# A change to a kernel

A Trainium2 kernel in Tile. Each change is traced through the code before it is run; then its result is given, and at the end why.

## The inputs

From the reference program:

~~~python
D_MODEL = 1024
BATCH = 1
SEQ = 1024
DEPTH = 1
HEAD_DIM = 64
D_MIX = D_MODEL
DIFF_HEADS = (3 * D_MIX) // (8 * HEAD_DIM)
DIFF_DV = HEAD_DIM
DIFF_DK = HEAD_DIM // 2
DSA_HEADS = (3 * D_MIX) // (8 * HEAD_DIM)
DSA_DH = HEAD_DIM
DSA_LATENT = 2 * HEAD_DIM
N_IDX_HEADS = 8
D_IDX = 64
DSA_TOPK_MAX = 256
RET_HEADS = D_MIX // HEAD_DIM - DIFF_HEADS - DSA_HEADS
RET_DK = HEAD_DIM
RET_DV = HEAD_DIM
RET_CHUNK = 128
Q_BLOCK = 128
ROPE_BASE = 10000.0
NORM_EPS = 1e-6
NEG = -1e30
IDX_SCALE = (N_IDX_HEADS ** -0.5) * (D_IDX ** -0.5)
IN_SIZES = (
    DIFF_HEADS * 2 * DIFF_DK,
    DIFF_HEADS * 2 * DIFF_DK,
    DIFF_HEADS * DIFF_DV,
    DSA_HEADS * DSA_DH,
    DSA_LATENT,
    N_IDX_HEADS * D_IDX,
    D_IDX,
    N_IDX_HEADS,
    RET_HEADS * RET_DK,
    RET_HEADS * RET_DK,
    RET_HEADS * RET_DV,
    D_MIX,
)
IN_COLS = sum(IN_SIZES)
kernel_name = "hymba_style_diff_dsa_retention_trunk"
_drawn_inputs = setup_inputs
def setup_inputs(seed: int = 0) -> dict:
    key = jax.random.key(seed)
    ks = jax.random.split(key, 11)
    f32 = jnp.float32
    x = jax.random.normal(ks[0], (BATCH, SEQ, D_MODEL), f32)
    attn_norm = 1.0 + 0.02 * jax.random.normal(ks[1], (DEPTH, D_MODEL), f32)
    w_in = jax.random.normal(ks[2], (DEPTH, D_MODEL, IN_COLS), f32) * D_MODEL ** -0.5
    diff_lambda = 0.1 * jax.random.normal(ks[3], (DEPTH, 4, DIFF_DK), f32)
    diff_norm = 1.0 + 0.02 * jax.random.normal(ks[4], (DEPTH, DIFF_DV), f32)
    kv_norm = 1.0 + 0.02 * jax.random.normal(ks[5], (DEPTH, DSA_LATENT), f32)
    w_uk = jax.random.normal(ks[6], (DEPTH, DSA_HEADS, DSA_DH, DSA_LATENT), f32) * DSA_LATENT ** -0.5
    w_uv = jax.random.normal(ks[7], (DEPTH, DSA_HEADS, DSA_LATENT, DSA_DH), f32) * DSA_LATENT ** -0.5
    ret_norm = 1.0 + 0.02 * jax.random.normal(ks[8], (DEPTH, RET_DV), f32)
    w_out = jax.random.normal(ks[9], (DEPTH, D_MIX, D_MODEL), f32) * (D_MIX ** -0.5) * (2 * DEPTH) ** -0.5
    final_norm = 1.0 + 0.02 * jax.random.normal(ks[10], (D_MODEL,), f32)
    return {"x": x, "attn_norm": attn_norm, "w_in": w_in, "diff_lambda": diff_lambda,
            "diff_norm": diff_norm, "kv_norm": kv_norm, "w_uk": w_uk, "w_uv": w_uv,
            "ret_norm": ret_norm, "w_out": w_out, "final_norm": final_norm}
def setup_inputs(seed=0):
    import zlib
    import numpy as np
    out = dict(_drawn_inputs(seed))
    spreads = {}
    factors = {'attn_norm': 4.254,
     'diff_lambda': 3.831,
     'diff_norm': 8.0,
     'kv_norm': 8.0,
     'ret_norm': 8.0,
     'final_norm': 2.922}
    for name, (base, spread) in spreads.items():
        noise = np.random.default_rng([zlib.crc32(name.encode()), seed]).standard_normal(out[name].shape)
        drawn = base * np.exp(spread * noise) if base else spread * noise
        out[name] = __import__('jax').numpy.asarray(drawn.astype(out[name].dtype))
    for name, factor in factors.items():
        out[name] = (out[name] * factor).astype(out[name].dtype)
    return out
~~~

## The kernel

This version passes the check below. Parts that the changes do not touch are left out, as marked.

~~~python
import math
from contextlib import ExitStack
import numpy as np
import concourse.bass as bass
import concourse.tile as tile
from concourse import mybir
from concourse.masks import make_identity
F = mybir.dt.float32
FR = mybir.dt.float32r
BF = mybir.dt.bfloat16
I32 = mybir.dt.int32
AF = mybir.ActivationFunctionType
OP = mybir.AluOpType
PSUM = bass.MemoryType.PSUM
S = 1024
D = 1024
NB = 8
KC = 8
TOPK = 256
NEG = -1e30
EPS = 1e-6
LAM_INIT = 0.8 - 0.6 * math.exp(-0.3 * 0)
# ... lines 23 to 29 stand in the diff
    trig = np.concatenate([np.cos(ang.astype(np.float64)), np.sin(ang.astype(np.float64))], 1)
    lg = np.log(1.0 - 2.0 ** (-5.0 - np.arange(4.0)))
    p = np.arange(S, dtype=np.float64)[:, None] + 1.0
    decay = np.concatenate([np.exp(p * lg), np.exp(-p * lg) * 64 ** -0.5], 1)
    return trig.astype(np.float32), decay.astype(np.float32)
def interleave(*streams):
    live = [[g, float(total), 0.0] for g, total in streams]
    while live:
        s = min(live, key=lambda v: v[2] / v[1])
        try:
            s[2] += next(s[0])
        except StopIteration:
            live.remove(s)
def drain(*gens):
    for g in gens:
        for _ in g:
            pass
class Trunk:
    def __init__(self, ctx, tc, ins, out):
        self.tc, self.nc = tc, tc.nc
# ... lines 50 to 61 stand in the diff
        return self.ps.tile([128, 1024], F, name=self.name("pS"), tag="S", bufs=2)
    def pB(self, shape=(128, 512)):
        return self.ps.tile(list(shape), F, name=self.name("pB"), tag="B", bufs=4)
    def cp(self, eng, out, in_):
        if eng == "a":
            self.nc.scalar.activation(out, in_, AF.Copy)
        elif eng == "v":
            self.nc.vector.tensor_copy(out, in_)
        else:
            self.nc.gpsimd.tensor_scalar(out, in_, 1.0, 0.0, op0=OP.mult, op1=OP.add)
    def split(self, hi, lo, src, e1="a", e2="v"):
        self.cp(e1, hi, src)
        (self.nc.vector if e2 == "v" else self.nc.gpsimd).tensor_tensor(lo, src, hi.bitcast(F), OP.subtract)
    def mv(self, out, in_):
        self.nc.sync.dma_start(out.bitcast(F), in_.bitcast(F))
    def mm3(self, ps, wh, wl, xh, xl, start, stop):
        mm = self.nc.tensor.matmul
        mm(ps, wh, xh, start=start, stop=False)
        mm(ps, wh, xl, start=False, stop=False)
        mm(ps, wl, xh, start=False, stop=stop)
    def setup(self):
        nc, i = self.nc, self.i
        nc.scalar.preload_act_table_set("natural_log_exp_and_others")
        self.ident = self.const("ident", [128, 128])
        make_identity(nc, self.ident)
        self.gb = self.slot("gb", [128, 1024])
        nc.scalar.dma_start(self.gb, bass.AP(tensor=i["attn_norm"].tensor, offset=i["attn_norm"].offset,
                                             ap=[[0, 128], [1, 1024]]))
# ... lines 90 to 97 left out
        self.cb = self.const("cb", [128, 1024], BF)
        nc.gpsimd.memset(self.cb, 0.0)
        nc.gpsimd.affine_select(out=self.cb[:, 896:], in_=self.cb[:, 896:], compare_op=OP.is_ge, fill=NEG,
                                base=0, pattern=[[-1, 128]], channel_multiplier=1)
        self.ct = self.const("ct", [128, 128])
        nc.gpsimd.memset(self.ct, 1.0)
        nc.gpsimd.affine_select(out=self.ct, in_=self.ct, compare_op=OP.is_ge, fill=0.0,
                                base=0, pattern=[[1, 128]], channel_multiplier=-1)
# ... lines 106 to 111 left out
    def setup_late(self):
        nc, i = self.nc, self.i
        self.g2 = {}
# ... lines 115 to 123 left out
        nc.gpsimd.dma_start(dl, bass.AP(tensor=i["diff_lambda"].tensor, offset=i["diff_lambda"].offset,
                                        ap=[[0, 128], [32, 4], [1, 32]]))
        pr = self.slot("pr", [128, 2, 32])
        nc.vector.tensor_tensor(pr, dl[:, 0:4:2, :], dl[:, 1:4:2, :], OP.mult)
        e = self.const("lam2", [128, 2])
        nc.vector.tensor_reduce(e, pr, axis=mybir.AxisListType.X, op=OP.add)
        nc.scalar.activation(e, e, AF.Exp)
        self.nlam = self.const("nlam", [128, 1])
        nc.vector.tensor_tensor(self.nlam, e[:, 1:2], e[:, 0:1], OP.subtract)
        nc.vector.tensor_scalar(self.nlam, self.nlam, -LAM_INIT, None, op0=OP.add)
        m1 = self.sb.tile([128, NB, 72], F, name="trigdec", tag="m1")
# ... lines 135 to 137 left out
    def rstd_small(self, ss, scale, tag):
        nc = self.nc
        w = ss.shape[1]
        t = self.sb.tile([128, 4, w], F, name=self.name("rs"), tag=tag, bufs=2)
        v, r, q, z = (t[:, j] for j in range(4))
        nc.vector.tensor_scalar(v, ss, scale, EPS, op0=OP.mult, op1=OP.add)
        nc.scalar.activation(r, v, AF.Ln)
        nc.scalar.activation(r, r, AF.Exp, scale=-0.5)
        nc.vector.tensor_tensor(q, r, r, OP.mult)
        nc.vector.tensor_tensor(q, q, v, OP.mult)
        nc.vector.tensor_scalar(q, q, -0.5, 1.5, op0=OP.mult, op1=OP.add)
        nc.vector.tensor_tensor(z, r, q, OP.mult)
        return z
# ... lines 151 to 157 stand in the diff
        nc.vector.scalar_tensor_tensor(xt, xt, r, self.gb, op0=OP.mult, op1=OP.mult)
    def prep_b(self, b):
        nc = self.nc
        xt = self.x.pop(b)
        p = self.pS()
        for k in range(KC):
            nc.tensor.transpose(p[:, k * 128:(k + 1) * 128], xt[:, k * 128:(k + 1) * 128], self.ident)
        pv = p.rearrange("p (k s) -> p k s", k=KC)
        sl = slice(b * 128, (b + 1) * 128)
        self.split(self.uh[:, :, sl], self.ul[:, :, sl], pv)
    def wload(self, c0, w):
# ... lines 169 to 171 left out
        for k0 in range(0, KC, kk):
            raw = self.slot("wr", [128, kk, w])
            nc.sync.dma_start(raw, self.i["w_in"][0, k0 * 128:(k0 + kk) * 128, c0:c0 + w].rearrange(
                "(k p) c -> p k c", p=128))
            raws.append(raw)
        return raws, kk, w
    def wsplit(self, ld):
        raws, kk, w = ld
        hs, ls = [], []
        for raw in raws:
            h = self.slot("wh", [128, kk, w], FR)
            l = self.slot("wl", [128, kk, w], FR)
            self.split(h, l, raw, "g", "g")
# ... lines 185 to 208 stand in the diff
        def load(n):
            if n < N and n not in raw:
                raw[n] = self.wload(units[n][1], units[n][2])
        def split(n):
            if n < N and n not in w:
                load(n)
                w[n] = self.wsplit(raw[n])
        split(0)
        load(1)
        split(1)
# ... lines 219 to 228 stand in the diff
            kind, c0, width, evac, label = units[n]
            w.pop(n - 1, None)
            split(n)
            if kind == "b":
                for half in range(2):
                    if half == 0:
# ... lines 235 to 254 stand in the diff
            sl = slice(half * 512, half * 512 + 512)
            self.split(h[:, sl], l[:, sl], ps)
        return h, l, evac
    def lazy(self, make, key, done=None):
        box = {}
        def evac(half, ps):
# ... lines 261 to 264 left out
            if half == 1 and done:
                done()
        return evac
    def idx_key(self):
        nc = self.nc
        self.kkh, self.kkl = self.slot("kkh", [128, S], FR), self.slot("kkl", [128, S], FR)
        self.iwt = self.slot("iwt", [128, S])
        self.iw = self.const("iw", [128, NB, 8])
        def evac(half, ps):
# ... lines 274 to 294 left out
    def idx_scores(self, t, q2):
# ... lines 296 to 305 left out
        for a in range(2):
            h = 2 * t + a
            for b in range(NB - 1, 1, -1):
# ... lines 309 to 318 left out
                if h == 0:
                    nc.vector.tensor_scalar(acc, rel, iw, None, op0=OP.mult)
                else:
                    nc.vector.scalar_tensor_tensor(acc, rel, iw, acc, op0=OP.mult, op1=OP.add)
                if h == 7:
                    nc.vector.tensor_tensor(acc[:, n - 128:], acc[:, n - 128:], self.cb[:, 896:], OP.add)
                yield n / 1024 * 1.2
    def topk(self):
        nc = self.nc
# ... lines 328 to 334 stand in the diff
            nc.vector.memset(thr[:, j:j + 1], float(nv[b] - 2 * TOPK + 1))
        def count(b, t, op, cnt):
            nc.vector.tensor_scalar(jv[:, :nv[b]], sc[b], t, 0.0, op0=op, op1=OP.add, accum_out=cnt)
        for key, grp in (("d", gd), ("a", ga)):
            c = self.const("tk_c" + key, [128, len(grp)], I32)
            m = self.const("tk_m" + key, [128, len(grp)], I32)
            cnt = self.const("tk_n" + key, [128, len(grp)])
            st[key] = (c, m, cnt)
            for j, b in enumerate(grp):
                count(b, 0.0, OP.is_ge, cnt[:, j:j + 1])
            nc.vector.tensor_scalar(m, cnt, float(TOPK), -1.0, op0=OP.is_lt, op1=OP.mult)
            nc.vector.tensor_scalar(c, m, 1 << 30, None, op0=OP.bitwise_xor)
            yield 2.4
        for bit in range(30, -1, -1):
            nxt = (1 << bit) >> 1
            c, m, cnt = st["a"]
# ... lines 351 to 354 left out
            c, m, cnt = st["d"]
            for j, b in enumerate(gd):
                count(b, c[:, j:j + 1].bitcast(F), OP.is_ge, cnt[:, j:j + 1])
            nc.vector.tensor_scalar(m, cnt, float(TOPK), float(1 << bit), op0=OP.is_lt, op1=OP.mult)
            nc.vector.scalar_tensor_tensor(c, m, nxt, c, op0=OP.bitwise_xor, op1=OP.bitwise_xor)
            c, m, cnt = st["a"]
            nc.vector.tensor_tensor(cnt, cnt, thr, OP.is_gt)
            nc.vector.tensor_scalar(m, cnt, float(1 << bit), float(nxt), op0=OP.mult, op1=OP.add)
            nc.vector.tensor_tensor(c, m, c, OP.bitwise_xor)
            yield 1.6
        c, m, cnt = st["a"]
        w = self.const("tk_w", [128, 2, len(ga)])
        for j, b in enumerate(ga):
            count(b, c[:, j:j + 1].bitcast(F), OP.is_gt, cnt[:, j:j + 1])
        cf = c.bitcast(F)
        nc.vector.scalar_tensor_tensor(w[:, 0], cf, -1.0, cf, op0=OP.mult, op1=OP.max)
        nc.vector.tensor_scalar(w[:, 1], cnt, float(TOPK), 2.0 ** -24 * (1 + 2.0 ** -10), op0=OP.is_ge, op1=OP.mult)
# ... lines 372 to 383 stand in the diff
                nc.vector.tensor_scalar(nd, nd, -1.0, float(TOPK), op0=OP.mult, op1=OP.add)
                nc.vector.tensor_scalar(eq, sc[b], T, None, op0=OP.is_equal)
                nc.vector.tensor_tensor_scan(pre, eq, eq, 0.0, OP.add, OP.bypass)
# ... lines 387 to 397 stand in the diff
        nc.vector.tensor_scalar(v, p, EPS, None, op0=OP.add)
        nc.scalar.activation(r, v, AF.Ln)
        nc.scalar.activation(r, r, AF.Exp, scale=-0.5)
        nc.gpsimd.tensor_tensor(sq, r, r, OP.mult)
        nc.gpsimd.tensor_tensor(sq, sq, v, OP.mult)
        nc.gpsimd.tensor_scalar(sq, sq, -0.5, 1.5, op0=OP.mult, op1=OP.add)
        nc.vector.scalar_tensor_tensor(y, y, gain, r, op0=OP.mult, op1=OP.mult)
        nc.vector.tensor_tensor(y, y, sq, OP.mult)
    def ret_evac(self, key):
        nc = self.nc
        qk = {"q": 0, "k": 4}.get(key)
        def evac(b, ps):
            if b % 4 == 0:
                self.__dict__.setdefault("r" + key, []).append(self.slot("r" + key, [128, 4, 256]))
            dst = self.__dict__["r" + key][b // 4][:, b % 4, :]
# ... lines 413 to 419 stand in the diff
            sn = self.trig[:, b, 32:64][:, None, None, :].to_broadcast([128, 4, 2, 32])
            nc.vector.tensor_tensor(t1, pv, cs, OP.mult)
            nc.vector.tensor_tensor(t2, pv, sn, OP.mult)
            dv = dst.rearrange("p (h a c) -> p h a c", h=4, a=2)
            nc.gpsimd.tensor_tensor(dv[:, :, 0], t1[:, :, 0], t2[:, :, 1], OP.subtract)
            nc.gpsimd.tensor_tensor(dv[:, :, 1], t2[:, :, 0], t1[:, :, 1], OP.add)
            sc = self.dec[:, b, qk:qk + 4][:, :, None].to_broadcast([128, 4, 64])
            d3 = dst.rearrange("p (h c) -> p h c", h=4)
            nc.gpsimd.tensor_tensor(d3, d3, sc, OP.mult)
# ... lines 429 to 435 stand in the diff
        def view(key, b):
            return self.__dict__["r" + key][b // 4][:, b % 4, :]
        def s1(b):
            q, k, v = (view(key, b) for key in "qkv")
            p = self.pB((128, 4, 128))
# ... lines 441 to 447 stand in the diff
            qkt = tl["qkt", b]
            pa = self.pS().rearrange("p (c a s) -> p c a s", c=2, a=4)
            for h in range(4):
                r = slice(64 * (h % 2), 64 * (h % 2) + 64)
                nc.tensor.matmul(pa[:, h % 2, h // 2], qkt[r, 2 + h // 2], qkt[r, h // 2], start=True, stop=True)
            kv = self.slot("atkv", [128, 6, 128])
            at = kv[:, 0:4].rearrange("p (c a) s -> p c a s", c=2)
            nc.vector.tensor_tensor(at, pa[:, :, 0:2], self.ct[:, None, None, :].to_broadcast([128, 2, 2, 128]),
                                    OP.mult)
            tl["at", b] = at
            if b < NB - 1:
                k, v = view("k", b), view("v", b)
                pk = self.pB((128, 2, 128))
# ... lines 461 to 463 left out
                nc.vector.tensor_tensor(kv[:, 4:6], pk, self.bm[:, None, :].to_broadcast([128, 2, 128]), OP.mult)
                tl["kv", b] = kv[:, 4:6]
        def s3(b):
            qkt, at, v = tl.pop(("qkt", b)), tl.pop(("at", b)), view("v", b)
# ... lines 468 to 483 left out
        for t in range(NB + 2):
            for f, d in ((s1, 0), (s2, 1), (s3, 2)):
                if 0 <= t - d < NB:
                    f(t - d)
                    yield 1.0
        for half in range(2):
            for a in range(2):
                self.rms_cs(oc[a][:, half * 512:half * 512 + 512], self.g2["ret_norm"], self.bd)
                yield 2.0
    def dv_evac(self):
        self.v = self.sb.tile([128, NB, 384], F, name=self.name("v"), tag="v")
        def evac(b, ps):
            self.nc.scalar.activation(self.v[:, b, :], ps, AF.Copy)
        return evac
    def stack4(self, h, l, order):
        nc = self.nc
        out = []
        for j in range(4):
            q = self.slot("st", [128, S], FR)
            for r, c in enumerate(order):
                src = h if c == "h" else l
# ... lines 505 to 545 stand in the diff
        sc = 32 ** -0.5
        y = self.slot("y", [128, S])
        self.y[pair] = y
        def scores(a, i):
            n = 128 * (i + 1)
            ps = []
            for c in range(2):
                j = 2 * a + c
                p = self.pS()
                for c0 in range(0, n, 512):
                    e = min(n, c0 + 512)
                    nc.tensor.matmul(p[:, c0:e], sq[j][:, i * 128:(i + 1) * 128], sk[j][:, c0:e],
                                     start=True, stop=True)
                ps.append(p)
            return ps
        def soft(a, i, ps):
            n = 128 * (i + 1)
            P = []
            mx = self.sb.tile([128, 4], F, name=self.name("mx"), tag="mx", bufs=6)
            for c in range(2):
                t = self.slot("pp", [128, n])
                nc.vector.tensor_tensor_reduce(t, ps[c][:, :n], self.cb[:, 1024 - n:], -sc, 3e38, OP.add, OP.min,
# ... lines 568 to 588 stand in the diff
        def keys(h):
            kh, kl = self.slot("kh", [128, S], FR), self.slot("kl", [128, S], FR)
            for half in range(2):
                p = self.pB()
                sl = slice(half * 512, half * 512 + 512)
                self.mm3(p, self.uk[:, 0, h], self.uk[:, 1, h], self.ckh[:, sl], self.ckl[:, sl], True, True)
                self.split(kh[:, sl], kl[:, sl], p)
            return kh, kl
        kk = [keys(a) for a in range(2)]
        if pair < 2:
            self.uk_load(pair + 1)
        def scores(a, i):
            n = 128 * (i + 1)
            p = self.pS()
            qb = q2[a][:, i * 128:(i + 1) * 128]
            for c0 in range(0, n, 512):
                e = min(n, c0 + 512)
                nc.tensor.matmul(p[:, c0:e], qb, kk[a][0][:, c0:e], start=True, stop=False)
                nc.tensor.matmul(p[:, c0:e], qb, kk[a][1][:, c0:e], start=False, stop=True)
            return p
        def soft(a, i, p):
            n = 128 * (i + 1)
            mx = self.sb.tile([128, 4], F, name=self.name("mx"), tag="mx", bufs=6)
# ... lines 612 to 617 stand in the diff
        yield 0.0
        GB = 2
        c = 3 + pair
# ... lines 621 to 627 stand in the diff
                if gated:
                    nc.vector.tensor_tensor(y, o, y, OP.mult)
                else:
# ... lines 631 to 638 stand in the diff
        self.ckh, self.ckl = self.slot("ckh", [128, S], FR), self.slot("ckl", [128, S], FR)
        def evac(half, ps):
            sl = slice(half * 512, half * 512 + 512)
            nc.scalar.activation(self.ck[:, sl], ps, AF.Copy)
            self.rms_cs(self.ck[:, sl], self.kvg, self.od)
            self.split(self.ckh[:, sl], self.ckl[:, sl], self.ck[:, sl])
        return evac
    def up_load(self):
# ... lines 647 to 649 left out
        uv = self.sb.tile([128, 2, 384], FR, name="uv", tag="m1")
        self.uvh, self.uvl = uv[:, 0], uv[:, 1]
        self.split(self.uvh, self.uvl, raw, "g", "g")
    def uk_load(self, pair):
        nc, i = self.nc, self.i
        raw = self.slot("ukr", [128, 2, 128])
        nc.sync.dma_start(raw, i["w_uk_t"][:, 2 * pair:2 * pair + 2, :])
        uk = self.sb.tile([128, 2, 2, 128], FR, name=self.name("uk"), tag="uk")
        self.split(uk[:, 0], uk[:, 1], raw, "g", "g")
        self.uk = uk
    def kv_up(self):
        self.v = self.sb.tile([128, NB, 384], F, name=self.name("v"), tag="v")
        for b in range(NB):
            sl = slice(b * 128, (b + 1) * 128)
            p = self.pB((128, 384))
            self.mm3(p, self.ckh[:, sl], self.ckl[:, sl], self.uvh, self.uvl, True, True)
            self.cp("a", self.v[:, b, :], p)
    def gate_evac(self, c):
# ... lines 668 to 674 stand in the diff
                if fresh[0]:
                    self.y[c] = self.slot("y", [128, S])
            y = self.y[c][:, sl]
            if fresh[0]:
                nc.vector.tensor_copy(y, ps)
            else:
                nc.vector.tensor_tensor(y, ps, y, OP.mult)
# ... lines 682 to 692 stand in the diff
        self.iq2, self.hl = {}, {}
        def q_evac(t):
            b2 = {}
            def evac(half, ps):
# ... lines 697 to 701 left out
            return evac
        def hl_evac(key):
            b2 = {}
            def evac(half, ps):
# ... lines 706 to 710 left out
            return evac
# ... lines 712 to 716 left out
        def B(label, c0, evac):
            return ("b", c0, 128, evac, label)
        def gt(c):
            return B(f"g{c}", C_G + 128 * c, self.gate_evac(c))
        def dqk(p):
            return [B(f"dq{p}", C_DQ + 128 * p, hl_evac("dq")), B(f"dk{p}", C_DK + 128 * p, hl_evac("dk"))]
        def sqt(p):
            return B(f"sq{p}", C_SQ + 128 * p, hl_evac("sq"))
        units = [B("ik", C_IK, self.lazy2(self.idx_key))]
# ... lines 726 to 757 stand in the diff
        T = self.topk()
        def some(g, n):
            for _ in range(n):
                yield next(g)
        interleave((self.until(G, "rv"), 62.0), (some(T, 34), 55.0))
        interleave((self.until(G, "dk0"), 21.0), (self.retention(), 25.0), (T, 70.0))
        self.up_load()
# ... lines 765 to 785 stand in the diff
        drain(self.dsa(2))
        self.project()
    def lazy2(self, make):
        b2 = {}
        def evac(half, ps):
            if half == 0:
                b2["e"] = make()
            b2["e"](half, ps)
# ... lines 794 to 800 stand in the diff
        self.wol = self.sb.tile([128, KC, D], FR, name="wol", tag="ul")
        for k in range(KC):
            raw = self.slot("wo", [128, D])
            nc.sync.dma_start(raw, i["w_out"][0, k * 128:(k + 1) * 128, :])
            self.split(self.woh[:, k], self.wol[:, k], raw, "g", "g")
    def project(self):
        nc, i = self.nc, self.i
# ... lines 808 to 816 stand in the diff
        xs = {}
        def load(b):
            if b < NB:
# ... lines 820 to 823 left out
        for b in range(NB):
            load(b + 2)
            xt = xs.pop(b)
            sl = slice(b * 128, (b + 1) * 128)
            for dh in range(2):
                ds = slice(dh * 512, dh * 512 + 512)
                p = self.pB()
                for n, k in enumerate((6, 7, 0, 1, 2, 3, 4, 5)):
                    mm = nc.tensor.matmul
                    mm(p, yh[k][:, sl], woh[:, k, ds], start=n == 0, stop=False)
# ... lines 834 to 840 stand in the diff
            nc.vector.scalar_tensor_tensor(xt, xt, r, fn, op0=OP.mult, op1=OP.mult)
            nc.scalar.dma_start(self.out[0, sl, :], xt)
_INS = ["x", "attn_norm", "w_in", "diff_lambda", "diff_norm", "kv_norm", "ret_norm", "w_out", "final_norm"]
def kernel(**inputs):
    import concourse.bacc as bacc
    from concourse.bass_utils import run_bass_kernel_spmd
# ... lines 847 to 853 left out
    for k, a in host.items():
        arrays[f"in_{k}_dram"] = a
        ins[k] = nc.dram_tensor(f"in_{k}_dram", a.shape, mybir.dt.from_np(a.dtype), kind="ExternalInput").ap()
    out = nc.dram_tensor("out_0_dram", (1, S, D), F, kind="ExternalOutput").ap()
# ... lines 858 to 863 left out
~~~

## The check

Each version is built for the chip and then run in the instruction-level simulator with its race detector on. The run must end, and the outputs must be finite and agree with the reference within bounds. A version can fail by a data race, a semaphore race, a deadlock, NaN or inf, wrong values, a read of memory that it has not written, or a refusal by the build. The simulator fills memory that was never written with NaN and refuses most reads of bytes that still belong to an earlier tile. Tile gives a tile its slot at its first write; tiles of one tag take their slots in the order in which the code first writes them, while other ready work may be reordered; a deadlock over slots is found when the kernel is built. The race detector takes semaphore waits and drains, with what follows from them, as order. Queue order serves between TensorE's matmuls and transposes, except in the row-tile case below; on another engine it does not order a compute instruction's write after an earlier compute instruction's read, whatever the distance. It also counts as data races, when nothing orders them, two engines on one PSUM bank and 32-partition quadrant, reads included; two matmuls from different row tiles of one tiling mode into one bank and quadrant; and two Pool instructions in which different Q7 cores both read or both write the same 16 partitions, the cores being counted from each operand's start partition. A wait on an engine's compute instruction covers its earlier compute instructions. Most reads of SBUF or PSUM bytes last written under another tensor's name are refused, padding included.

## Change 1, to the kernel above

~~~diff
--- before.py
+++ after.py
@@ -23,7 +23,8 @@
 IDX_SCALE = (8 ** -0.5) * (64 ** -0.5)
 C_DQ, C_DK, C_DV, C_SQ, C_CKV, C_IQ, C_IK, C_RQ, C_RK, C_RV, C_G = (
     0, 384, 768, 1152, 1536, 1664, 2176, 2248, 2504, 2760, 3016)
-NSLOT = 24
+NSLOT = 23
+NHALF = 6
 def _tables():
     inv = (np.float32(10000.0) ** (-np.arange(32, dtype=np.float32) / np.float32(32))).astype(np.float32)
     ang = (np.arange(S, dtype=np.float32)[:, None] * inv[None, :]).astype(np.float32)
@@ -50,12 +51,20 @@
         self.i, self.out = ins, out
         self.sb = ctx.enter_context(tc.tile_pool(name="sb", bufs=1))
         self.ps = ctx.enter_context(tc.tile_pool(name="ps", bufs=1, space=PSUM))
+        self.dr = ctx.enter_context(tc.tile_pool(name="dr", bufs=1, space=bass.MemoryType.DRAM))
         self.n = 0
+        self.y, self.yd = {}, {}
     def name(self, base):
         self.n += 1
         return f"{base}{self.n}"
     def slot(self, base, shape, dt=F):
         return self.sb.tile(shape, dt, name=self.name(base), tag="s", bufs=NSLOT)
+    def half(self, base, shape=(128, 512), dt=F):
+        return self.sb.tile(list(shape), dt, name=self.name(base), tag="h", bufs=NHALF)
+    def spill(self, c):
+        d = self.dr.tile([128, S], F, name=f"sp{c}", tag=f"sp{c}")
+        self.nc.sync.dma_start(d, self.y.pop(c))
+        self.yd[c] = d
     def const(self, base, shape, dt=F):
         return self.sb.tile(shape, dt, name=base, tag=base)
     def pS(self):
@@ -151,7 +160,7 @@
     def prep_a(self, b):
         nc = self.nc
         xt = self.x[b]
-        junk = self.slot("junk", [128, 1024], BF)
+        junk = self.half("junk", [128, 1024], BF)
         ss = self.sb.tile([128, 1], F, name=self.name("ss"), tag="ss", bufs=2)
         nc.scalar.activation(junk, xt, AF.Square, accum_out=ss)
         r = self.rstd_small(ss, 1.0 / D, "rs1")
@@ -185,24 +194,32 @@
             hs += [h[:, j] for j in range(kk)]
             ls += [l[:, j] for j in range(kk)]
         return hs, ls
-    def gemm_b(self, w, half, evac):
+    def gemm_b(self, w, half, evac, done):
         hs, ls = w
         ps = self.pB()
         sl = slice(half * 512, half * 512 + 512)
         for k in range(KC):
             self.mm3(ps, hs[k], ls[k], self.uh[:, k, sl], self.ul[:, k, sl], k == 0, k == KC - 1)
+            if k % 2 and k < KC - 1:
+                yield 1.3
         evac(half, ps)
-    def gemm_a(self, w, width, b, evac):
+        self.labels |= done
+        yield 1.3
+    def gemm_a(self, w, width, b, evac, done):
         hs, ls = w
         ps = self.pB((128, width))
         sl = slice(b * 128, (b + 1) * 128)
+        mm = self.nc.tensor.matmul
         for k in range(KC):
             uh, ul = self.uh[:, k, sl], self.ul[:, k, sl]
-            mm = self.nc.tensor.matmul
             mm(ps, uh, hs[k], start=k == 0, stop=False)
             mm(ps, uh, ls[k], start=False, stop=False)
             mm(ps, ul, hs[k], start=False, stop=k == KC - 1)
+            if k == 3:
+                yield 12 * max(width / 512 * 0.216, 0.108)
         evac(b, ps)
+        self.labels |= done
+        yield 12 * max(width / 512 * 0.216, 0.108)
     def gemm(self, units):
         raw, w = {}, {}
         N = len(units)
@@ -219,10 +236,8 @@
         yield 0.0
         for half in range(2):
             for n in range(2):
-                self.gemm_b(w[n], half, units[n][3])
-                if half == 1:
-                    self.labels.add(units[n][4])
-                yield 5.2
+                lb = units[n][4]
+                yield from self.gemm_b(w[n], half, units[n][3], {(lb, half)} | ({lb} if half else set()))
             if half == 0:
                 load(2)
         for n in range(2, N):
@@ -235,20 +250,14 @@
                         load(n + 1)
                     else:
                         split(n + 1)
-                    self.gemm_b(w[n], half, evac)
-                    if half == 1:
-                        self.labels.add(label)
-                    yield 5.2
+                    yield from self.gemm_b(w[n], half, evac, {label} if half else set())
             else:
                 for b in range(NB):
                     if b == 3:
                         load(n + 1)
                     if b == 5:
                         split(n + 1)
-                    self.gemm_a(w[n], width, b, evac)
-                    if b == NB - 1:
-                        self.labels.add(label)
-                    yield 24 * max(width / 512 * 0.216, 0.108)
+                    yield from self.gemm_a(w[n], width, b, evac, {label} if b == NB - 1 else set())
     def hl_tile(self, base):
         h, l = self.slot(base + "h", [128, S], FR), self.slot(base + "l", [128, S], FR)
         def evac(half, ps):
@@ -328,7 +337,7 @@
         gd, ga = (7, 2), (6, 5, 4, 3)
         nv = {b: 128 * (b + 1) for b in range(2, NB)}
         sc = self.sc
-        jv, ja = self.slot("jv", [128, 1024], BF), self.slot("ja", [128, 1024], BF)
+        jv, ja = self.half("jv", [128, 1024], BF), self.half("ja", [128, 1024], BF)
         st = {}
         thr = self.const("thr", [128, len(ga)])
         for j, b in enumerate(ga):
@@ -372,12 +381,19 @@
         nc.vector.tensor_tensor(w[:, 0], w[:, 0], w[:, 1], OP.mult)
         nc.vector.tensor_tensor(cf, cf, w[:, 0], OP.add)
         yield 2.4
-        self.bias = {0: self.cb[:, 896:], 1: self.cb[:, 768:]}
+        self.bias = {0: self.cb[:, 896:], 1: self.cb[:, 768:], 2: self.const("bias2", [128, 384], BF)}
+        self.bdr = {}
+        for grp in ((7, 6), (5, 4, 3)):
+            t, o = self.slot("bias", [128, 2048], BF), 0
+            for b in grp:
+                self.bias[b] = t[:, o:o + nv[b]]
+                o += nv[b]
+            self.bdr[grp] = t
         for key, grp in (("d", gd), ("a", ga)):
             c, m, cnt = st[key]
             for j, b in enumerate(grp):
                 n, T = nv[b], c[:, j:j + 1].bitcast(F)
-                bias = self.const(f"bias{b}", [128, n], BF)
+                bias = self.bias[b]
                 gt, eq, pre = jv[:, :n], ja[:, :n], self.slot("pre", [128, n])
                 nd = self.sb.tile([128, 1], F, name=self.name("nd"), tag="nd", bufs=2)
                 count(b, T, OP.is_gt, nd)
@@ -387,11 +403,22 @@
                 nc.vector.scalar_tensor_tensor(eq, pre, nd, eq, op0=OP.is_le, op1=OP.mult)
                 nc.vector.tensor_tensor(eq, eq, gt, OP.add)
                 nc.vector.tensor_scalar(bias, eq, -1.0, -NEG, op0=OP.add, op1=OP.mult)
-                self.bias[b] = bias
                 yield n / 1024 * 5
+        for grp, t in self.bdr.items():
+            d = self.dr.tile([128, 2048], BF, name=self.name("bsp"), tag=self.name("bsp"))
+            nc.sync.dma_start(d[:, :1920], t[:, :1920])
+            self.bdr[grp] = d
+    def bias_back(self):
+        for grp, d in self.bdr.items():
+            t, o = self.slot("bias", [128, 2048], BF), 0
+            self.nc.sync.dma_start(t[:, :1920], d[:, :1920])
+            for b in grp:
+                n = 128 * (b + 1)
+                self.bias[b] = t[:, o:o + n]
+                o += n
     def rms_cs(self, y, gain, ones):
         nc = self.nc
-        sq, v, r = (self.slot(q, [128, 512]) for q in ("sq", "va", "ra"))
+        sq, v, r = (self.half(q) for q in ("sq", "va", "ra"))
         nc.scalar.activation(sq, y, AF.Square)
         p = self.pB()
         nc.tensor.matmul(p, ones, sq, start=True, stop=True)
@@ -413,7 +440,7 @@
             if qk is None:
                 nc.scalar.activation(dst, ps, AF.Copy)
                 return
-            t12 = self.slot("rt", [128, 2, 4, 2, 32])
+            t12 = self.half("rt", [128, 2, 4, 2, 32])
             t1, t2 = t12[:, 0], t12[:, 1]
             pv = ps.rearrange("p (h a c) -> p h a c", h=4, a=2)
             cs = self.trig[:, b, 0:32][:, None, None, :].to_broadcast([128, 4, 2, 32])
@@ -429,7 +456,7 @@
         return evac
     def retention(self):
         nc = self.nc
-        st = self.slot("rst", [128, 2, 128])
+        st = self.half("rst", [128, 2, 128])
         oc = [self.slot("oc", [128, S]) for _ in range(2)]
         self.y[6], self.y[7] = oc
         tl = {}
@@ -441,7 +468,7 @@
             for a in range(2):
                 nc.tensor.transpose(p[:, a], q[:, a * 128:(a + 1) * 128], self.ident)
                 nc.tensor.transpose(p[:, 2 + a], k[:, a * 128:(a + 1) * 128], self.ident)
-            qkt = self.slot("qkt", [128, 4, 128])
+            qkt = self.half("qkt", [128, 4, 128])
             nc.scalar.activation(qkt, p, AF.Copy)
             tl["qkt", b] = qkt
         def s2(b):
@@ -505,41 +532,46 @@
                 self.mv(q[r * 32:(r + 1) * 32], src[j * 32:(j + 1) * 32])
             out.append(q)
         return out
-    def attend(self, pair, scores, soft, lag, GB=2):
+    def attend(self, pair, stages, GB=2):
         nc = self.nc
         steps = [(g, a, i) for g in range(NB // GB - 1, -1, -1) for a in range(2)
                  for i in range(g * GB, g * GB + GB)]
-        pend, pts = [], {}
+        scores, soft, comb = stages
+        pts, val = {}, {}
         W = GB * 128
-        for s in steps + [None] * lag:
-            if s:
-                sp = scores(s[1], s[2])
-            if len(pend) == lag or not s:
-                (g, a, i), pr = pend.pop(0)
+        N = len(steps)
+        for t in range(N + 2):
+            if t < N:
+                val[t] = scores(*steps[t][1:])
+            if t >= 2:
+                g, a, i = steps[t - 2]
+                pr = val.pop(t - 2)
                 if (g, a) not in pts:
                     pts[g, a] = self.sb.tile([128, NB, W], F, name=self.name("pt"), tag="pt", bufs=2)
                 pt = pts[g, a]
                 qo = (i - g * GB) * 128
                 for k0 in range(0, i + 1, 4):
                     nk = min(4, i + 1 - k0)
-                    t = self.pB((128, 4, 128))
+                    p = self.pB((128, 4, 128))
                     for k in range(nk):
-                        nc.tensor.transpose(t[:, k], pr[:, (k0 + k) * 128:(k0 + k + 1) * 128], self.ident)
-                    self.cp("a", pt[:, k0:k0 + nk, qo:qo + 128], t[:, :nk])
-                if a == 1 and i == g * GB + GB - 1:
-                    o = self.pB((128, W))
-                    n = g * GB + GB
-                    for k in range(n):
-                        lo = max(0, (k - g * GB) * 128)
-                        for c in range(2):
-                            h = 2 * pair + c
-                            nc.tensor.matmul(o[c * 64:(c + 1) * 64, lo:], self.v[:, k, h * 64:(h + 1) * 64],
-                                             pts[g, c][:, k, lo:], start=k == 0, stop=k == n - 1,
-                                             skip_group_check=True)
-                    yield (g, o)
-            if s:
-                pend.append((s, soft(s[1], s[2], sp)))
-            yield None
+                        nc.tensor.transpose(p[:, k], pr[:, (k0 + k) * 128:(k0 + k + 1) * 128], self.ident)
+                    self.cp(self.evac_eng[k0 // 4], pt[:, k0:k0 + nk, qo:qo + 128], p[:, :nk])
+            if 0 <= t - 1 < N:
+                val[t - 1] = comb(val[t - 1])
+            if t < N:
+                val[t] = soft(*steps[t][1:], val[t])
+            if t >= 2 and a == 1 and i == g * GB + GB - 1:
+                o = self.pB((128, W))
+                n = g * GB + GB
+                for k in range(n):
+                    lo = max(0, (k - g * GB) * 128)
+                    for c in range(2):
+                        h = 2 * pair + c
+                        nc.tensor.matmul(o[c * 64:(c + 1) * 64, lo:], self.v[:, k, h * 64:(h + 1) * 64],
+                                         pts[g, c][:, k, lo:], start=k == 0, stop=k == n - 1,
+                                         skip_group_check=True)
+                yield 0.5, (g, o)
+            yield (steps[min(t, N - 1)][2] + 1) / 4.5, None
     def diff(self, pair):
         nc = self.nc
         sq, sk = self.stq, self.stk
@@ -568,21 +600,24 @@
                                                mx[:, c:c + 1])
                 nc.scalar.activation(t, t, AF.Exp, bias=mx[:, c:c + 1], scale=-1.0, accum_out=mx[:, 2 + c:3 + c])
                 P.append(t)
-            nc.vector.reciprocal(mx[:, 2:4], mx[:, 2:4])
-            nc.vector.tensor_tensor(mx[:, 3:4], mx[:, 3:4], self.nlam, OP.mult)
-            nc.gpsimd.tensor_scalar(P[0], P[0], mx[:, 2:3], 1.0, op0=OP.mult, op1=OP.mult)
-            nc.vector.scalar_tensor_tensor(P[1], P[1], mx[:, 3:4], P[0], op0=OP.mult, op1=OP.add)
+            return P, mx
+        def comb(v):
+            P, mx = v
+            nc.vector.reciprocal(mx[:, 0:2], mx[:, 2:4])
+            nc.vector.scalar_tensor_tensor(mx[:, 1:2], mx[:, 1:2], self.nlam, mx[:, 2:3], op0=OP.mult, op1=OP.mult)
+            nc.vector.scalar_tensor_tensor(P[1], P[1], mx[:, 1:2], P[0], op0=OP.mult, op1=OP.add)
+            nc.gpsimd.tensor_scalar(P[1], P[1], mx[:, 0:1], 1.0, op0=OP.mult, op1=OP.mult)
             return P[1]
         GB = 2
-        for ev in self.attend(pair, scores, soft, 1, GB):
+        self.evac_eng = "aa"
+        for cost, ev in self.attend(pair, (scores, soft, comb), GB):
             if ev:
                 g, o = ev
                 self.cp("a", y[:, g * GB * 128:(g + 1) * GB * 128], o)
                 half = g * GB // 4
                 if g * GB % 4 == 0:
                     self.rms_cs(y[:, half * 512:half * 512 + 512], self.g2["diff_norm"], self.bd)
-            else:
-                yield 1.5
+            yield cost
     def dsa(self, pair, done=None):
         nc = self.nc
         q2 = self.q2
@@ -612,6 +647,9 @@
             t = self.slot("pp", [128, n])
             nc.vector.tensor_tensor_reduce(t, p[:, :n], self.bias[i], -0.125, 3e38, OP.add, OP.min, mx[:, 0:1])
             nc.scalar.activation(t, t, AF.Exp, bias=mx[:, 0:1], scale=-1.0, accum_out=mx[:, 1:2])
+            return t, mx
+        def comb(v):
+            t, mx = v
             nc.vector.reciprocal(mx[:, 1:2], mx[:, 1:2])
             nc.gpsimd.tensor_scalar(t, t, mx[:, 1:2], 1.0, op0=OP.mult, op1=OP.mult)
             return t
@@ -621,7 +659,8 @@
         gated = c in self.y
         if not gated:
             self.y[c] = self.slot("y", [128, S])
-        for ev in self.attend(pair, scores, soft, 2, GB):
+        self.evac_eng = "av"
+        for cost, ev in self.attend(pair, (scores, soft, comb), GB):
             if ev:
                 g, o = ev
                 y = self.y[c][:, g * GB * 128:(g + 1) * GB * 128]
@@ -631,8 +670,7 @@
                     self.cp("a", y, o)
                 if done:
                     done(g)
-            else:
-                yield 1.5
+            yield cost
     def ckv_evac(self):
         nc = self.nc
         self.ck = self.slot("ck", [128, S])
@@ -668,7 +706,7 @@
         nc = self.nc
         def evac(half, ps):
             sl = slice(half * 512, half * 512 + 512)
-            e = self.slot("ge", [128, 512])
+            e = self.half("ge")
             nc.scalar.activation(e, ps, AF.Exp, scale=-1.0)
             if half == 0:
                 fresh[0] = c not in self.y
@@ -682,11 +720,12 @@
             nc.scalar.activation(e, e, AF.Ln, bias=1.0)
             nc.scalar.activation(e, e, AF.Exp, scale=-1.0)
             nc.gpsimd.tensor_tensor(y, y, e, OP.mult)
+            if half == 1 and not fresh[0]:
+                self.spill(c)
         fresh = [None]
         return evac
     def run(self):
         nc = self.nc
-        self.y, self.g = {}, {}
         self.setup()
         self.bm = self.const("bm", [128, 128])
         nc.vector.tensor_scalar(self.bm, self.bd, 64.0, None, op0=OP.mult)
@@ -726,32 +765,29 @@
         units += [B(f"iq{t}", C_IQ + 128 * t, q_evac(t)) for t in range(4)]
         units += [("a", C_DV, 384, dv_evac, "dv"), ("a", C_RQ, 256, self.ret_evac("q"), "rq"),
                   ("a", C_RK, 256, self.ret_evac("k"), "rk"), ("a", C_RV, 256, self.ret_evac("v"), "rv")]
-        units += dqk(0) + [gt(6)] + dqk(1) + [gt(7)] + dqk(2) + [gt(0), gt(1)]
-        units += [B("ckv", C_CKV, self.lazy2(self.ckv_evac)), sqt(0), gt(2), sqt(1), gt(4), gt(3), gt(5), sqt(2)]
+        units += dqk(0) + [gt(6), gt(7)] + dqk(1) + [gt(0), gt(3)] + dqk(2) + [gt(1)]
+        units += [B("ckv", C_CKV, self.lazy2(self.ckv_evac)), sqt(0), gt(4), gt(2), sqt(1), gt(5), sqt(2)]
         self.labels = set()
         G = self.gemm(units)
         def stacks():
             self.stq = self.stack4(self.hl["dq"][0], self.hl["dq"][1], "hlhl")
             self.stk = self.stack4(self.hl["dk"][0], self.hl["dk"][1], "hhll")
             self.hl.clear()
-        def run(k):
-            for _ in range(k):
-                next(G)
         self.prep_a(0)
         self.prep_a(1)
         next(G)
         for b in range(4):
             self.prep_b(b)
             self.prep_a(b + 2)
-        run(1)
+        drain(self.until(G, ("ik", 0)))
         for b in range(4, 6):
             self.prep_a(b + 2)
             self.prep_b(b)
-        run(1)
+        drain(self.until(G, ("iq0", 0)))
         self.setup_late()
         for b in range(6, 8):
             self.prep_b(b)
-        run(2)
+        drain(self.until(G, "iq0"))
         for t in range(4):
             interleave((self.idx_scores(t, self.iq2[t]), 9.4),
                        (self.until(G, f"iq{t + 1}" if t < 3 else "dv"), 10.4 if t < 3 else 20.0))
@@ -765,21 +801,23 @@
         self.uk_load(0)
         stacks()
         drain(self.until(G, "g6"))
-        interleave((self.diff(0), 25.0), (self.until(G, "dk1"), 21.0))
-        stacks()
-        drain(self.until(G, "g7"))
-        interleave((self.diff(1), 25.0), (self.until(G, "dk2"), 21.0))
+        interleave((self.diff(0), 25.0), (self.until(G, "dk1"), 31.0))
         stacks()
         drain(self.until(G, "g0"))
-        interleave((self.diff(2), 25.0), (self.until(G, "sq0"), 31.0))
-        self.kv_up()
+        interleave((self.diff(1), 25.0), (self.until(G, "dk2"), 31.0))
+        stacks()
+        drain(self.until(G, "g1"))
+        interleave((self.diff(2), 25.0), (self.until(G, "g4"), 31.0))
+        self.bias_back()
         def stack_q():
             self.q2 = self.stack2(self.hl["sq"][0], self.hl["sq"][1])
             self.hl.clear()
         stack_q()
-        interleave((self.dsa(0), 25.0), (self.until(G, "g4"), 31.0))
+        self.kv_up()
+        drain(self.until(G, "g2"))
+        interleave((self.dsa(0), 25.0), (self.until(G, "g5"), 21.0))
         stack_q()
-        interleave((self.dsa(1), 25.0), (self.until(G, "sq2"), 31.0))
+        interleave((self.dsa(1), 25.0), (self.until(G, "sq2"), 10.0))
         stack_q()
         drain(G)
         self.out_weights()
@@ -794,7 +832,10 @@
         return evac
     def until(self, g, label):
         while label not in self.labels:
-            yield next(g)
+            c = next(g, None)
+            if c is None:
+                return
+            yield c
     def out_weights(self):
         nc, i = self.nc, self.i
         self.woh = self.sb.tile([128, KC, D], FR, name="woh", tag="uh")
@@ -808,9 +849,11 @@
         yh, yl = {}, {}
         woh, wol = self.woh, self.wol
         for c in (6, 7, 0, 1, 2, 3, 4, 5):
+            if c in self.yd:
+                self.y[c] = self.slot("yb", [128, S])
+                nc.sync.dma_start(self.y[c], self.yd[c])
             yh[c], yl[c] = self.slot("yh", [128, S], FR), self.slot("yl", [128, S], FR)
-            self.split(yh[c], yl[c], self.y[c])
-            del self.y[c]
+            self.split(yh[c], yl[c], self.y.pop(c))
         fn = self.slot("fn", [128, D])
         nc.sync.dma_start(fn, bass.AP(tensor=i["final_norm"].tensor, offset=i["final_norm"].offset,
                                       ap=[[0, 128], [1, 1024]]))
@@ -834,7 +877,7 @@
                     mm(p, yh[k][:, sl], wol[:, k, ds], start=False, stop=False)
                     mm(p, yl[k][:, sl], woh[:, k, ds], start=False, stop=n == KC - 1)
                 nc.vector.tensor_tensor(xt[:, ds], p, xt[:, ds], OP.add)
-            junk = self.slot("junk", [128, 1024], BF)
+            junk = self.half("junk", [128, 1024], BF)
             ss = self.sb.tile([128, 1], F, name=self.name("ss"), tag="ss", bufs=2)
             nc.scalar.activation(junk, xt, AF.Square, accum_out=ss)
             r = self.rstd_small(ss, 1.0 / D, "rs1")
~~~

### Trace

1. Hunks in order.
- `NSLOT` 24→23; new tag "h" with `NHALF = 6` slots of 2 KiB; a DRAM pool `dr`; `spill`; `self.y` made in `__init__`.
- `junk`, `jv`, `ja`, `sq/va/ra`, `rt`, `rst`, `qkt`, `ge` move from "s" to "h".
- `gemm_b` and `gemm_a` become generators that yield inside a PSUM accumulation; labels gain `(lb, half)`.
- `bias3..7` become two "s" tiles, stored to DRAM and reloaded by `bias_back`.
- `attend` takes stages `scores, soft, comb`; the algebra of `diff` changes; `evac_eng` is added.
- Gates are reordered; gated `y` tiles are spilled; `project` reloads them.

2. Shapes in "h". `qkt` [128,4,128] F is 2048 B, `rt` 512 floats is 2048 B, `jv` 1024 BF is 2048 B, `rst` is 1024 B. All fit 2 KiB. A bias tile of 2048 BF is 4096 B, an ordinary "s" slot.

3. SBUF space. Slots give −4096 and "h" +12288. The old bias constants took (384+512+640+768+896+1024)·2 = 8448 B and `bias2` keeps 768, so −7680. Net +512 B. The visible tags after the change: `uh`+`ul` 65536, "s" 94208, "h" 12288, `v` 12288, `pt` 16384, m1 3072, `uk` 2048, `cb` 2048, `bias2` 768, five 128-wide constants 2560, `iw` 256, about 800 of small tiles. That is 212256 B; `dl`, if its own tag, makes 212768. The Trainium skill's SBUF page gives about 208 KiB usable, 212992 B. It fits, narrowly; some allocations are unprinted, so the total is an estimate.

4. Does "h" deadlock in retention? `jv` and `ja` live until topk ends. In trip t=2, `s1(2)` makes `qkt` 2 while 1 lives; `s3(0)` then needs `rst` at the earliest. That is 2+2+1 = 5, under `NHALF`. At t=3, `qkt` 0 has gone: 2+1+3 = 6, equal to `NHALF`. `rt` belongs to rq and rk, which end before "rv". `rms_cs` takes 3 after the last `qkt`. In diff it is 3 plus, at other times, one `ge`. Six suffices, since first writes follow code order.

5. Does "s" deadlock while topk writes bias? T has 59.0 of cost left against a total of 70, so it ends at fraction 0.84. Around G's second half of dk0 (0.743): bias 2, `pre` 1, `rq/rk/rv` 3, `atkv` 2, `oc` 2, hl 4, weights 2+2+1 = 19. At the start: `sc` 1, r 6, weights 3 = 10. Under 23; the omitted part of `s3` could add little.

6. "s" in diff(0): `stq/stk` 8, `y[0]` 1, `pp` 3, hl 2, weights 5 = 19 at dq1's second half, when `y[7]` is already spilled. The `pp` count: after `soft(t)`, P1 of t−1 and two of t are held, and the transposes of t−1 precede the next soft. diff(1) adds the fresh `y[3]`: 20.

7. diff(2) with ckv, sq0, g4: at sq0's second half y2,y3 2, st 8, pp 3, ckh/ckl 2, hl 2, weights 5 = 22. If g4's second half met it too, y4 makes 23, still the limit. In fact diff's cost is about 19 of 25, so it ends in g4's first half.

8. dsa(0): `kk` 4, q2 about 2 (`stack2` is not printed), y3,y4,y5 3, ck 2, bias 2, pp 2, hl 2, weights 5 = 22. dsa(1) has less. project: 16 yh/yl, `fn`, and about three x tiles = 20.

9. The idx phase gains nothing from the moves yet loses one slot. With dv's weights 8 and rq's split 5, `sc` 1, `kkh/kkl` 2: 16, plus q2 and `rel` tiles in omitted lines. This could reach 23 or pass it; the deciding lines are left out, so it stays a risk and not a finding.

10. PSUM "B" has 4 buffers. G now holds one accumulation over a yield. Another stream holds one or two: `p` is evacuated at once, `o` is consumed by `diff` or `dsa` on receipt. At most 3. Interleaved matmuls then start groups in other banks; the PSUM page confines a `first_mm` clear to its own bank and quadrants, and `pB` tiles each have a bank. G's partial sum survives.

11. Start-up labels. `until(G, ("ik", 0))` runs after `prep_b` 0..3, which fill columns 0..511 that half 0 reads. `("iq0", 0)` ends before `load(2)`, as the old `run(1)` did. `until(G, "iq0")` follows `prep_b` 6 and 7. The label is added before the last yield, so each drain stops after the evacuation.

12. `attend` indices, N=16. t=0: scores, soft. t=1: scores, comb(0), soft. t=2: scores, transposes of step 0, comb(1), soft. t=16: transposes of 14, comb(15). t=17: transposes of 15, final `o`. Every `pr` has been combed. `pt` for the next g is first written after `o`'s matmuls of this g, so two buffers hold. `evac_eng[k0 // 4]` has index 0 or 1; the VectorE copy reads PSUM and writes SBUF, legal.

13. Is diff still right? `mx[:,0:2] = 1/mx[:,2:4]`; `mx1 = r1·nlam·s0`; P1 becomes P1·r1·nlam·s0 + P0, then times r0 = 1/s0, giving P1·r1·nlam + P0·r0. Same value. Overwriting `mx[:,0:2]` follows the Exp that uses them as bias; Tile tracks that write-after-read.

14. Bias bytes. Group (7,6) covers 1024+896 = 1920 and (5,4,3) covers 768+640+512 = 1920, so the stores read only written columns. `self.bdr[grp] = d` assigns an existing key while iterating, which is legal. `bias_back` uses the same offsets, before `dsa(0)`; bias 0, 1 and 2 stay on chip.

15. Spills. g6, g7 come after retention, g0 after diff(0), g1 after diff(1), g2 after diff(2); each finds `y[c]`, multiplies both halves, and only at half 1 pops it. g3, g4, g5 are fresh and precede dsa 0, 1, 2, whose `gated` branch multiplies. `project` reloads 6,7,0,1,2 from `yd` and takes 3,4,5 from `y`. The DMA page leaves two DMAs unordered without a semaphore; the DRAM tiles are Tile's, so the reload waits on the store.

16. The late order: sq0 is done by "g4", so `stack_q` has its data; sq1 runs only after `hl.clear()`. `kv_up` rewrites `v` after diff(2)'s last read, with `ckh`, `ckl` written. `self.g` is dropped and no printed line reads it.

17. Weighing: no printed line yields a fault. The remaining risks are slots in the idx phase (a deadlock) and the narrow SBUF total. The riskiest new access is the bias reload, closed by `t[:, :1920]` on both sides after full writes of 1920 columns. The forecast is a pass.

Verdict before the run: it passes the check (chance of passing: 75 in 100).

### Result

The version passed the check.

## Why change 1 passed

A near version read memory that it had not written, or went out of bounds:

~~~text
RuntimeError: Attempt to read data for sbuf tensor uh_87 (id: 16) accessed memory that's partially uninitialized
~~~

From that version to this one (the hunks that bear on the fault; 19 others are left out):

~~~diff
--- before.py
+++ after.py
@@ -186,5 +195,5 @@
             ls += [l[:, j] for j in range(kk)]
         return hs, ls
-    def gemm_b(self, w, half, evac):
+    def gemm_b(self, w, half, evac, done):
         hs, ls = w
         ps = self.pB()
@@ -195,6 +204,7 @@
                 yield 1.3
         evac(half, ps)
+        self.labels |= done
         yield 1.3
-    def gemm_a(self, w, width, b, evac):
+    def gemm_a(self, w, width, b, evac, done):
         hs, ls = w
         ps = self.pB((128, width))
@@ -226,8 +237,6 @@
         for half in range(2):
             for n in range(2):
-                yield from self.gemm_b(w[n], half, units[n][3])
-                self.labels.add((units[n][4], half))
-                if half:
-                    self.labels.add(units[n][4])
+                lb = units[n][4]
+                yield from self.gemm_b(w[n], half, units[n][3], {(lb, half)} | ({lb} if half else set()))
             if half == 0:
                 load(2)
~~~

The riskiest spot is start-up. `drain(self.until(G, ("iq0", 0)))` must return before G begins ik's second half, because `prep_b(6)` and `prep_b(7)` come later. `until` tests the label only between resumes of G.

In the passing version `self.labels |= done` stands before the last `yield 1.3` of `gemm_b`. At that yield the label is present, so G stays parked there. Only the later `drain(self.until(G, "iq0"))` resumes it, with all of `uh` filled.

In the near version `self.labels.add((units[n][4], half))` stood after `yield from self.gemm_b(...)`. The label appeared only when G was resumed. That same `next` ran on through `load(2)` into ik's half 1 and issued the matmuls of k=0 and k=1 before yielding. They read columns 512 to 1023 of `uh`. `prep_b` 4 and 5 had written 512 to 767; 768 to 1023 were unwritten. This fits "sbuf tensor uh_87 … partially uninitialized"; the message names no instruction, so the matmul is the likely reader.

The rule comes from the check and the message: bytes must be written before they are read. Tile orders a read only after writes traced earlier. The overrun after `("ik", 0)` would be harmless: iq0's half 0 reads columns 0 to 511, already written.

On a chip. No chip run of this version is shown, and a pass in the simulator leaves that open.

The trace in hindsight. The forecast was right. Step 11 decided it: "The label is added before the last yield, so each drain stops after the evacuation", together with `("iq0", 0)` ending before `load(2)`. It did not say which columns of `uh` a later label would expose, and step 17 ranked the bias reload as riskier. Step 9 rested on left-out lines; steps 3, 5 and 8 partly did, through unprinted allocations, `s3` and `stack2`. The pass settles those doubts for the build: the slots of "s" and "h" suffice and SBUF has room.

To carry over. When a generator that drives instruction emission gains inner yields, check whether its progress label is set before or after its last yield, and trace which reads one extra resume would emit before their writers.
